# A change to a kernel

A Trainium2 kernel in raw Bass. Each change is traced through the code before it is run; then its result is given, and at the end why.

## The inputs

From the reference program:

~~~python
D_MODEL = 1024
BATCH = 1
SEQ = 512
DEPTH = 2
N_A = DEPTH // 2
N_B = DEPTH - N_A
POOL_WINDOWS = (2, 4, 8, 16)
POOL_GROUP = D_MODEL // len(POOL_WINDOWS)
N_HEADS = 16
HEAD_DIM = 64
N_KV_GROUPS = 4
HEADS_PER_GROUP = N_HEADS // N_KV_GROUPS
CMP_STRIDE = 16
CMP_LEN = 2 * CMP_STRIDE
CMP_HIDDEN = 128
SLC_BLOCK = 64
N_SELECT = 16
WINDOW = 512
Q_BLOCK = 64
N_BRANCH = 3
ROPE_THETA = 500000.0
ROT_DIM = HEAD_DIM // 4
D_FF = 2816
CONV_W = 3
PLE_DIM = 256
EPS = 1e-6
NEG = -1e30
FORCE_SCORE = 1e4
N_Q_HEADS = 8
N_KV_HEADS = 2
GROUP = N_Q_HEADS // N_KV_HEADS
WINDOW_2 = 128
ATTN_BLOCK = WINDOW_2
Q_WIDTH = N_Q_HEADS * HEAD_DIM
KV_WIDTH = N_KV_HEADS * HEAD_DIM
NUM_BUCKETS = 32
MAX_DISTANCE = 128
CONV_CHANNELS = D_MODEL // 2
CONV_WIDTH = 31
EVEN_IN = Q_WIDTH + 2 * KV_WIDTH + 2 * CONV_CHANNELS
EVEN_CAT = Q_WIDTH + CONV_CHANNELS
LRU_WIDTH = D_MODEL
LRU_HEADS = 8
LRU_BLOCK = LRU_WIDTH // LRU_HEADS
LRU_CONV_WIDTH = 4
RG_LRU_C = 8.0
RMS_EPS = 1e-6
LN_EPS = 1e-5
def setup_inputs(seed=0):
    out = dict(first_inputs(seed))
    for name, value in second_inputs(seed + 1).items():
        if name != "x":
            out[name + "_2"] = value
    return out
def setup_inputs(seed=0):
    import zlib
    import numpy as np
    out = dict(_drawn_inputs(seed))
    spreads = {}
    factors = {'norm_kv': 4.431,
     'cmp_pos_k': 8.0,
     'ffn_conv_b': 2.669,
     'norm_ple': 5.079,
     'norm_ffn1_2': 4.685,
     'norm_mix_2': 3.375,
     'norm_ffn2_2': 5.568,
     'attn_sinks_2': 27.675,
     'conv_ln_g_2': 22.066,
     'conv_ln_b_2': 22.727,
     'gate_a_b_2': 47.764,
     'gate_x_b_2': 31.503,
     'norm_final_2': 22.041,
     'conv_b_b_2': 8.0,
     'lru_conv_b_2': 4.387,
     'rel_bias_2': 3.17}
    for name, (base, spread) in spreads.items():
        noise = np.random.default_rng([zlib.crc32(name.encode()), seed]).standard_normal(out[name].shape)
        drawn = base * np.exp(spread * noise) if base else spread * noise
        out[name] = jnp.asarray(drawn.astype(out[name].dtype))
    for name, factor in factors.items():
        out[name] = (out[name] * factor).astype(out[name].dtype)
    return out
~~~

## The kernel

This version passes the check below. Parts that the changes do not touch are left out, as marked.

~~~python
from contextlib import ExitStack
import concourse.bass as bass
import numpy as np
from concourse import mybir
F32 = mybir.dt.float32
F32R = mybir.dt.float32r
BF16 = mybir.dt.bfloat16
I32 = mybir.dt.int32
ALU = mybir.AluOpType
ACT = mybir.ActivationFunctionType
AX = mybir.AxisListType.X
P = 128
T = 512
NT = T // P
D = 1024
ND = D // P
DFF = 2816
NF = DFF // P
# ... lines 19 to 31 left out
TAPS = 31
PAD = 3
CC = 4
# ... lines 35 to 64 left out
J0, TILES, SEGS_BEFORE = {}, [], [0]
for _name, _jobs, _tiles, _segs in STAGES:
    J0[_name] = len(TILES)
# ... lines 68 to 73 left out
PREPS = ["start", "up0", "ple0", "kv", "up1", "ple1", "final1", "up2", "mixe", "up3", "up4", "mixo", "up5", "final2"]
GAIN = {"up0": "ffn0", "ple0": "ple0", "kv": "kv", "up1": "ffn1", "ple1": "ple1", "up2": "ffn2", "mixe": "mixe",
        "up3": "ffn3", "up4": "ffn4", "mixo": "mixo", "up5": "ffn5"}
PREP_OF = {n: i for i, n in enumerate(PREPS)}
# ... lines 78 to 85 left out
FREE0, _at = {}, 4
for _name, _, _, _ in STAGES:
    FREE0[_name] = _at
    _at += ACC_READS[_name.rstrip("0123456789")]
STAGE_ORDER = []
for _name, _, _, _ in STAGES:
# ... lines 92 to 97 left out
NEXT_PREP = {"pool": "up0", "down0": "ple0", "ple0": "kv", "wout0": "up1", "down1": "ple1", "ple1": "final1",
# ... lines 99 to 104 left out
ROPE_FREE = [FREE0["kproj"] + 5 + _r for _r in range(4)] + [None] + [FREE0["qproj"] + 1 + _r for _r in range(8)]
# ... lines 106 to 108 left out
UNIT_ORDER_ACT = (("exp", 0), ("exp", 1), ("keep", 1), ("exp", 2), ("scale", 3), ("exp", 3), ("keep", 3))
UNIT_ORDER_DVE = (("peak", 0), ("keep", 0), ("negate", 0), ("peak", 1), ("factor", 0), ("negate", 1), ("factor", 1),
                  ("scale", 0), ("peak", 2), ("scale", 1), ("negate", 2), ("keep", 2), ("scale", 2), ("peak", 3),
                  ("negate", 3))
UNITS = 2 * NH
LAM_STEPS = 18
E_SCALED0, E_TURNED0, E_PV0, E_EXP0, E_KEPT_A0, E_FAC0 = 3 * UNITS, 4 * UNITS, 4 * UNITS, 4 * UNITS, 2 * UNITS, 2 * UNITS
def unit(u):
    c, half, b = u // 4, u // 2 % 2, u % 2
# ... lines 118 to 126 stand in the diff
        for i in range(n):
            body(i)
def build(nc, a, stop_after=None):
    with ExitStack() as ctx:
        def sb(name, shape, dt=F32, to=ctx):
            return to.enter_context(nc.sbuf_tensor(name, shape, dt))
        def sem(name):
            return ctx.enter_context(nc.semaphore(name))
# ... lines 135 to 138 left out
        h_hi = sb("h_hi", [P, ND, T], F32R)
# ... lines 140 to 145 left out
        sq = sb("sq", [P, T])
        sq_sum = sb("sq_sum", [P, T])
        taps_in = sb("taps_in", [P, 2, PAD + T])
# ... lines 149 to 223 left out
        bank = [ctx.enter_context(nc.psum_tensor(f"bank{i}", [P, T], F32)) for i in range(8)]
        STAT, CONV_A, CONV_G, MISC = 4, 5, 6, 7
        scratch = nc.dram_tensor("diag_scratch", [8 * (BLOCK_F + 1)], F32, kind="Internal")
        x_loaded, vec_loaded = sem("x_loaded"), sem("vec_loaded")
# ... lines 228 to 231 left out
        seg_done = sem("seg_done")
        acc_free = sem("acc_free")
        x_ready = sem("x_ready")
        h_hi_done, h_lo_done = sem("h_hi_done"), sem("h_lo_done")
        sq_done, sq_added = sem("sq_done"), sem("sq_added")
        stat_done, root_done, rs_done = sem("stat_done"), sem("root_done"), sem("rs_done")
        seeded, tapped, silu_done, hid_done = sem("seeded"), sem("tapped"), sem("silu_done"), sem("hid_done")
# ... lines 239 to 264 left out
        def col(name, m):
            at = VC[name] + m
            return vec[:, at:at + 1] if isinstance(at, int) else vec[:, bass.ds(at, 1)]
# ... lines 268 to 273 left out
        def _(sp):
            sp.dma_start(x[:], a["x"]).then_inc(x_loaded, 16)
# ... lines 276 to 292 left out
            for stage in enabled:
                if stage in J0:
                    load_all(stage)
                if stage in ("down0", "down1"):
                    l = int(stage[-1])
                    sp.wait_ge(hid_done, NF * (l + 1))
                    sp.dma_start(taps_in[:, :, PAD:], a["p"][l]).then_inc(p_loaded, 16)
# ... lines 300 to 311 left out
                if stage == "ein":
                    sp.wait_ge(seg_done, SEG0["ein"])
# ... lines 314 to 329 left out
            else:
                sp.wait_ge(x_ready, x_before(NEXT_PREP[stop_after]) + ND)
# ... lines 332 to 334 left out
        def _(pe):
# ... lines 336 to 339 left out
            def tile_of(slot, n):
                return w_hi[slot][:, n * P:(n + 1) * P], w_lo[slot][:, n * P:(n + 1) * P]
            def stats(prep):
                n = PREP_OF[prep]
                if n == 0:
                    pe.wait_ge(const_set, 3)
                pe.wait_ge(sq_added, 9 * (n + 1))
# ... lines 347 to 353 stand in the diff
                        pe.wait_ge(w_lo_done, J0[stage] + f + 1)
                        for g in range(2):
                            pe.wait_ge(acc_free, FREE0[stage] + 2 * f + g - 3)
                            for k in range(ND):
                                if u == 0 and g == 0:
                                    pe.wait_ge(h_lo_done, H_COUNT[stage] + k + 1)
# ... lines 360 to 366 stand in the diff
                def body(i):
                    for u in range(4):
                        m, half, slot = 2 * i + u // 2, u % 2, (J0[stage] + u) % 2
                        pe.wait_ge(w_lo_done, J0[stage] + 4 * i + u + 1)
                        if half == 0:
                            pe.wait_ge(x_ready, x_before(nxt) + m - 1)
                        pe.wait_ge(act_lo_done, NF * n + HALF_F * (half + 1) + 1)
                        for k in range(HALF_F):
                            kk = half * HALF_F + k
                            mm = three(bank[u // 2][:], *tile_of(slot, k), act_hi[:, kk], act_lo[:, kk],
                                       kk == 0, kk == NF - 1)
                        mm.then_inc(seg_done, 1)
                pairs(pe, ND // 2, body)
            def ple(l):
                stage = f"ple{l}"
                stats(stage)
                def body(i):
                    for u in range(2):
                        m, slot = 2 * i + u, (J0[stage] + u) % 2
                        pe.wait_ge(w_lo_done, J0[stage] + m + 1)
                        pe.wait_ge(acc_free, FREE0[stage] + 2 * m - 3)
                        for k in range(ND):
                            if u == 0:
                                pe.wait_ge(h_lo_done, H_COUNT[stage] + k + 1)
                            mm = three(bank[2 * u][:], *tile_of(slot, k), h_hi[:, k], h_lo[:, k], k == 0, k == ND - 1)
                        mm.then_inc(seg_done, 1)
                        pe.wait_ge(acc_free, FREE0[stage] + 2 * m - 2)
                        pe.wait_ge(p_lo_done, 2 * (l + 1))
                        for k in range(2):
                            mm = three(bank[2 * u + 1][:], *tile_of(slot, ND + k), p_hi[:, k], p_lo[:, k], k == 0, k == 1)
                        mm.then_inc(seg_done, 1)
                pairs(pe, ND // 2, body)
            def dense(stage, q, hi, lo, ready, base, residual=None, after=None):
                j = J0[stage] + q
                pe.wait_ge(w_lo_done, j + 1)
                for g in range(2):
                    n = 2 * q + g
                    if residual is None:
                        pe.wait_ge(acc_free, FREE0[stage] + n - 3)
                    elif n >= 4:
                        pe.wait_ge(x_ready, x_before(residual) + n - 3)
# ... lines 408 to 411 left out
                    mm.then_inc(seg_done, 1)
# ... lines 413 to 425 left out
            def pool():
                stats("start")
                pe.wait_ge(w_lo_done, 1)
                for m in range(ND):
                    if m >= 4:
                        pe.wait_ge(x_ready, m - 3)
# ... lines 432 to 436 left out
                    mm.then_inc(seg_done, 1)
            def attention_inputs():
# ... lines 439 to 444 left out
                for q in range(2):
                    j = J0["vproj"] + q
                    pe.wait_ge(w_lo_done, j + 1)
                    for kk in range(4):
                        k = 4 * q + kk
                        for t in range(NT):
                            if k == 0:
                                pe.wait_ge(acc_free, FREE0["vproj"] + t - 3)
# ... lines 453 to 456 left out
                            if k == ND - 1 or (k == 3 and t == NT - 1):
                                mm.then_inc(seg_done, 1)
# ... lines 459 to 463 left out
                pe.wait_ge(acc_free, FREE0["gates"] - 1)
# ... lines 465 to 503 left out
            def attention():
# ... lines 505 to 557 left out
                for u in range(UNITS + 3):
                    now, back = u < UNITS, 2 <= u < UNITS + 2
# ... lines 560 to 641 left out
            def odd():
# ... lines 643 to 647 left out
                for c in range(ND):
                    for g in range(2):
                        n = 2 * c + g
                        if n < 4:
                            pe.wait_ge(acc_free, FREE0["lgate"] + n - 3)
# ... lines 653 to 655 left out
                        three(bank[n % 4][:], *tile_of(j % 2, g * ND + c), r_hi[:, c], r_lo[:, c], True, True)\
                            .then_inc(seg_done, 1)
# ... lines 658 to 660 left out
            for stage in enabled:
# ... lines 662 to 689 left out
                elif stage == "wout2":
                    pe.wait_ge(acc_free, FREE0["ogate"] + ND)
# ... lines 692 to 694 left out
        def _(act):
            def split_w(j, count=None, segs=None):
                if j >= n_jobs:
                    return
                act.wait_ge(w_loaded[j % 2], 16 * (j // 2 + 1) if count is None else count)
                if j >= 2:
                    act.wait_ge(seg_done, SEGS_BEFORE[j - 1] if segs is None else segs)
                n = TILES[j] * P
                act.activation(w_hi[j % 2][:, 0:n], w_raw[j % 2][:, 0:n], ACT.Copy).then_inc(w_hi_done, 1)
            def wait_apart(s, count):
                act.wait_ge(s, count)
                if not isinstance(count, int):
                    act.wait_ge(const_set, 3)
            def root(prep):
                n = PREP_OF[prep]
                act.wait_ge(stat_done, n + 1)
                act.activation(rs[:], bank[STAT][:], ACT.Sqrt, bias=eps[:, 0:1], scale=1.0 / D).then_inc(root_done, 1)
            def prepare(prep, m):
                n = PREP_OF[prep]
                if n == 0:
                    if m == 0:
                        act.wait_ge(x_loaded, 16)
                else:
                    if not isinstance(m, int):
                        act.wait_ge(sq_added, 9 * n + m + 1)
                    wait_apart(x_ready, x_before(prep) + m + 1)
                if prep in GAIN:
                    act.activation(h_hi[:, m], x[:, m], ACT.Copy, scale=col(GAIN[prep], m)).then_inc(h_hi_done, 1)
                if isinstance(m, int):
                    act.wait_ge(sq_added, 9 * n + m + 1)
                act.activation(sq[:], x[:, m], ACT.Square).then_inc(sq_done, 1)
# ... lines 726 to 746 stand in the diff
                pairs(act, NF // 2, body)
            def glu_up(n):
                stage = f"up{n}"
                n0, j0, s0 = n * NF, J0[stage], SEG0[stage]
                def body(i):
                    for u in range(2):
# ... lines 753 to 758 stand in the diff
                        act.wait_ge(hid_done, n0 + f)
# ... lines 760 to 766 stand in the diff
                def body(i):
                    for u in range(4):
                        q, j = 4 * i + u, j0 + u
                        if isinstance(i, int):
                            split_w(j0 + q + 1)
                        else:
                            split_w(j + 1, 16 * ((j + 1) // 2 + 1) + 32 * i, s0 + q)
                        if u % 2 == 1:
                            prepare(nxt, 2 * i + u // 2)
                pairs(act, ND // 2, body)
            def ple(l):
                stage = f"ple{l}"
                j0, s0 = J0[stage], SEG0[stage]
                act.wait_ge(p_loaded, 16 * (l + 1))
                for k in range(2):
                    act.activation(p_hi[:, k], taps_in[:, k, PAD:], ACT.Copy).then_inc(p_hi_done, 1)
                root(stage)
                def body(i):
                    for u in range(2):
                        m, j = 2 * i + u, j0 + u
                        if isinstance(i, int):
                            split_w(j0 + m + 1)
                        else:
# ... lines 790 to 798 stand in the diff
                for m in range(ND):
                    prepare("start", m)
                split_w(0)
                root("start")
            def pool():
                split_w(1)
                for m in range(ND):
                    act.wait_ge(pool_step, POOL_U[m // 2])
                    act.activation(h_hi[:, m], pool_u[:, m // 2 % 2, m % 2], ACT.Copy).then_inc(pool_hi_done, 1)
                act.wait_ge(seg_done, ND)
                for m in range(ND):
                    prepare("up0", m)
            def attention_inputs():
                for m in range(ND):
                    act.activation(o_hi[:, m], x[:, m], ACT.Copy, scale=col("mix1", m)).then_inc(h2_hi_done, 1)
                root("kv")
# ... lines 815 to 820 left out
                act.wait_ge(acc_free, FREE0["gates"] + 2)
                act.activation(gates[:], gates[:], ACT.Sigmoid).then_inc(gates_done, 1)
                act.wait_ge(cmp_mm, 2)
                act.activation(cpos_b[:], bank[STAT][:, 256:258], ACT.Copy).then_inc(cmp_act, 1)
# ... lines 825 to 836 left out
            def attention():
# ... lines 838 to 844 left out
                def scale_last(u):
                    to = probs[u % 3][:, 6 * P:10 * P]
                    act.wait_ge(fac_done, 2 * u + 2)
                    act.activation(to, to, ACT.Copy, scale=stat4[:, u % 2, 3, 3:4]).then_inc(scaled_a, 1)
                def keep(u, kb):
# ... lines 850 to 852 left out
                    act.activation(hid[:, 1, kb * P:T], bank[5][:, kb * P:T], ACT.Copy).then_inc(kept_a, 1)
                def keep_o(c):
                    act.wait_ge(pv_done, 16 * (c + 1))
                    act.activation(o_hi[:, c], bank[6 + c % 2][:], ACT.Copy).then_inc(o_hi_done, 1)
# ... lines 857 to 859 left out
                for u in range(UNITS + 2):
                    now, back = u < UNITS, u >= 2
# ... lines 862 to 877 left out
            def residual(stage):
                nxt = NEXT_PREP[stage]
# ... lines 880 to 883 left out
            def even():
                root("mixe")
                for c in range(6):
                    split_w(J0["ein"] + c + 1)
                    if c < 4:
                        act.wait_ge(acc_free, FREE0["ein"] + 2 * c + 2)
                        act.activation(taps_in[:, c % 2, PAD:], taps_in[:, c % 2, PAD:], ACT.Sigmoid).then_inc(glu_sig, 1)
                        act.wait_ge(glu_done, c + 1)
                        act.activation(cy[:, c], glu[:, c, TAPS - 1:], ACT.Identity, bias=col("cb_b", c),
                                       scale=col("cb_w", (TAPS - 1) * CC + c)).then_inc(y_seed, 1)
# ... lines 894 to 904 left out
                for u in range(8):
                    if u + 1 < 8:
                        exps(u + 1)
                    for t in range(NT):
# ... lines 909 to 913 left out
                        act.activation(hid[:, t % 2, cols], bank[4 + t % 2][:, cols], ACT.Copy).then_inc(kept_a, 1)
                    if u % 2 == 1:
                        r = u // 2
                        act.wait_ge(pv_done, E_PV0 + 4 * u + 4)
                        act.activation(e_hi[:, r], bank[6 + r % 2][:], ACT.Copy).then_inc(o_hi_done, 1)
                for c in range(CC):
# ... lines 920 to 922 left out
                    act.activation(sq[:], cy[:, c], ACT.Square).then_inc(ln_sq, 1)
                act.wait_ge(ln_mm, 2)
                act.activation(silu_g[:], bank[STAT][:], ACT.Sqrt, bias=eps[:, 1:2], scale=1.0 / (CC * P)).then_inc(ln_act, 1)
                for c in range(CC):
                    act.wait_ge(ln_vec, CC + 2 + c)
                    act.activation(cy[:, c], cy[:, c], ACT.Silu, bias=col("ln_b", c), scale=col("ln_g", c)).then_inc(ln_act, 1)
                for c in range(CC):
                    act.wait_ge(ln_act, 2 + c)
                    act.activation(e_hi[:, CC + c], cy[:, c], ACT.Copy).then_inc(ln_hi, 1)
            def odd():
                act.wait_ge(lam_vec, 1)
                act.activation(lt[:, 1], lt[:, 0], ACT.Exp, scale=-1.0).then_inc(lam_act, 1)
                root("mixo")
                for q in range(4):
                    split_w(J0["rec"] + q + 1)
                    for g in range(2):
                        c = 2 * q + g
                        act.wait_ge(acc_free, FREE0["rec"] + c + 1)
                        act.activation(rc[:, c], taps_in[:, g, PAD:], ACT.Identity, bias=col("lru_b", c),
                                       scale=col("lru_w", 3 * ND + c)).then_inc(r_seed, 1)
                        act.wait_ge(r_tap, 3 * c + 3)
                        act.activation(r_hi[:, c], rc[:, c], ACT.Copy).then_inc(rc_hi, 1)
                split_w(J0["lgate"] + 1)
                for c in range(ND):
                    for g, (to, bias) in enumerate(((ra, "ga_b"), (ri, "gx_b"))):
                        act.wait_ge(seg_done, SEG0["lgate"] + 2 * c + g + 1)
                        act.activation(to[:, c], bank[(2 * c + g) % 4][:], ACT.Sigmoid, bias=col(bias, c)).then_inc(g_sig, 1)
# ... lines 950 to 952 left out
                def factors(hh):
                    for k in range(4):
# ... lines 955 to 957 left out
                        act.activation(expv[:, k], ra[:, c], ACT.Exp, scale=sp8[:, c:c + 1]).then_inc(lru_act, 1)
                    for k in range(4):
                        c = 4 * hh + k
                        act.wait_ge(lru_act, 12 * hh + k + 1)
                        act.activation(ra[:, c], ra[:, c], ACT.Tanh, scale=sp4[:, c:c + 1]).then_inc(lru_act, 1)
# ... lines 963 to 967 left out
                def gate_chunk(c):
                    act.wait_ge(acc_free, FREE0["ogate"] + c + 1)
                    act.activation(taps_in[:, c % 2, PAD:], taps_in[:, c % 2, PAD:], ACT.Gelu_apprx_tanh)\
                        .then_inc(gel_done, 1)
                    act.wait_ge(y_done, c + 1)
                    act.activation(r_hi[:, c], hid[:, c % 2], ACT.Copy).then_inc(y_hi, 1)
                factors(0)
                factors(1)
                for c in range(ND):
                    if c % 2 == 0 and c < 6:
                        split_w(J0["ogate"] + 2 + c // 2)
                    gate_chunk(c)
            for stage in enabled:
                if stage == "pool":
# ... lines 982 to 991 stand in the diff
                elif stage.startswith("ple"):
                    ple(int(stage[3:]))
                elif stage == "kproj":
                    attention_inputs()
                elif stage == "attn":
                    attention()
                elif stage == "final1":
                    root("final1")
                    for m in range(ND):
                        prepare("up2", m)
                elif stage == "final2":
                    root("final2")
# ... lines 1004 to 1010 left out
        def _(dve):
            def split_w(j, count=None):
                if j >= n_jobs:
                    return
                dve.wait_ge(w_hi_done, j + 1 if count is None else count)
                n = TILES[j] * P
                dve.tensor_tensor(w_lo[j % 2][:, 0:n], w_raw[j % 2][:, 0:n], w_hi[j % 2][:, 0:n].bitcast(F32),
                                  ALU.subtract).then_inc(w_lo_done, 1)
            def norm_factors(prep):
                n = PREP_OF[prep]
                dve.wait_ge(root_done, n + 1)
                dve.reciprocal(rs[:], rs[:]).then_inc(rs_done, 1)
                dve.wait_ge(rs_done, n + 1)
            def split_x(prep, m):
                dve.wait_ge(h_hi_done, H_COUNT[prep] + m + 1)
                dve.scalar_tensor_tensor(out=h_lo[:, m], in0=x[:, m], scalar=col(GAIN[prep], m),
                                         in1=h_hi[:, m].bitcast(F32), op0=ALU.mult, op1=ALU.subtract).then_inc(h_lo_done, 1)
            def add_to_x(prep, m, acc, factor):
                dve.scalar_tensor_tensor(out=x[:, m], in0=acc, scalar=factor, in1=x[:, m], op0=ALU.mult,
                                         op1=ALU.add).then_inc(x_ready, 1)
                dve.wait_ge(x_ready, x_before(prep) + m + 1)
            def start():
# ... lines 1033 to 1035 left out
                dve.memset(taps_in[:], 0.0).then_inc(acc_free, 1)
# ... lines 1037 to 1040 left out
                dve.wait_ge(x_loaded, 16)
# ... lines 1042 to 1044 left out
            def pool():
# ... lines 1046 to 1049 left out
                for g, w in enumerate(POOL_WINDOWS):
                    pair = pool_h[:, 2 * g:2 * g + 2]
                    cur = pair
                    for s in range(g + 1):
                        dve.wait_ge(pool_step, step)
                        to = pool_w[s % 2]
                        dve.tensor_tensor(to[:, :, CS:], cur[:, :, CS:], cur[:, :, CS - 2 ** s:CS - 2 ** s + T], ALU.add)\
# ... lines 1057 to 1066 left out
                    for k in range(2):
                        m = 2 * g + k
                        dve.wait_ge(pool_hi_done, m + 1)
                        dve.tensor_tensor(h_lo[:, m], pool_u[:, g % 2, k], h_hi[:, m].bitcast(F32), ALU.subtract)\
                            .then_inc(pool_lo_done, 1)
                split_w(1)
                for m in range(ND):
                    dve.wait_ge(seg_done, m + 1)
                    add_to_x("up0", m, bank[m % 4][:], col("pool_scale", m))
                for m in range(ND):
                    split_x("up0", m)
# ... lines 1078 to 1100 stand in the diff
                        dve.wait_ge(hid_done, n0 + f + 1)
                pairs(dve, NF // 2, body)
            def glu_up(n):
                stage = f"up{n}"
                n0, j0, s0 = n * NF, J0[stage], SEG0[stage]
                def body(i):
# ... lines 1107 to 1112 stand in the diff
                        dve.wait_ge(act_lo_done, n0 + f)
                        dve.tensor_tensor(hid[:, u], bank[2 * u + 1][:], rs[:], ALU.mult).then_inc(acc_free, 1)
# ... lines 1115 to 1121 stand in the diff
                factor = 1.0 if n < 2 else 0.5
                def body(i):
                    for u in range(4):
                        q = 4 * i + u
                        split_w(j0 + u + 1 if not isinstance(i, int) else j0 + q + 1, j0 + q + 2)
                        if u % 2 == 1:
                            m = 2 * i + u // 2
                            dve.wait_ge(seg_done, s0 + q + 1)
                            add_to_x(nxt, m, bank[u // 2][:], factor)
                            if nxt in GAIN:
                                split_x(nxt, m)
                pairs(dve, ND // 2, body)
            def ple(l):
                stage, nxt = f"ple{l}", NEXT_PREP[f"ple{l}"]
                j0, s0 = J0[stage], SEG0[stage]
                for k in range(2):
                    dve.wait_ge(p_hi_done, 2 * l + k + 1)
                    dve.tensor_tensor(p_lo[:, k], taps_in[:, k, PAD:], p_hi[:, k].bitcast(F32), ALU.subtract)\
                        .then_inc(p_lo_done, 1)
                norm_factors(stage)
                def body(i):
                    for u in range(2):
                        m = 2 * i + u
                        split_w(j0 + u + 1 if not isinstance(i, int) else j0 + m + 1, j0 + m + 2)
                        dve.wait_ge(seg_done, s0 + 2 * m + 1)
                        dve.tensor_tensor(ple_t[:, u], bank[2 * u][:], rs[:], ALU.mult).then_inc(acc_free, 1)
                        dve.wait_ge(seg_done, s0 + 2 * m + 2)
                        dve.wait_ge(sig_done, ND * l + m + 1)
# ... lines 1150 to 1159 stand in the diff
                if r < 5:
                    dve.tensor_tensor(hid[:, r % 2], acc, rs[:], ALU.mult).then_inc(acc_free, 1)
                else:
                    dve.scalar_tensor_tensor(out=hid[:, r % 2], in0=acc, scalar=QK_SCALE, in1=rs[:], op0=ALU.mult,
                                             op1=ALU.mult).then_inc(acc_free, 1)
            def rope_end(r, out):
                dve.wait_ge(rot_done, r + 1)
# ... lines 1167 to 1176 left out
                if r == 4:
                    for half in range(2):
                        rows = slice(half * HD, (half + 1) * HD)
                        ins = dve.tensor_tensor(out[rows, :, half, 0:NCMP], t[rows, half::2], c[rows, half::2, 0:NCMP],
                                                ALU.add)
                        ins.then_inc(roped if half else kvc_done, 1)
                else:
                    dve.tensor_tensor(out, t, c, ALU.add).then_inc(roped, 1)
            def attention_inputs():
                norm_factors("kv")
                dve.memset(taps_in[:, :, PAD:], 0.0).then_inc(cmp_vec, 1)
# ... lines 1188 to 1197 left out
                dve.tensor_scalar(ang[1][:], ang[0][:], col("freq", 0), None, ALU.mult).then_inc(trig_step, 1)
                dve.wait_ge(trig_step, 3)
                dve.tensor_scalar(ang[0][:], ang[1][:], 1.0 / TWO_PI, MAGIC, ALU.mult, ALU.add).then_inc(trig_step, 1)
                dve.wait_ge(trig_step, 4)
                dve.tensor_scalar(ang[0][:], ang[0][:], -MAGIC, None, ALU.add).then_inc(trig_step, 1)
                for i, c in enumerate((C1, C2, C3)):
                    dve.wait_ge(trig_step, 5 + i)
                    dve.scalar_tensor_tensor(out=ang[2 if i == 2 else 1][:], in0=ang[0][:], scalar=-c, in1=ang[1][:],
                                             op0=ALU.mult, op1=ALU.add).then_inc(trig_step, 1)
# ... lines 1207 to 1211 left out
                dve.scalar_tensor_tensor(out=ang[3][:], in0=ang[2][:], scalar=np.pi / 2, in1=ang[0][:], op0=ALU.add,
                                         op1=ALU.add).then_inc(trig_step, 1)
# ... lines 1214 to 1216 left out
                for q in range(4):
                    for n in (2 * q, 2 * q + 1):
                        dve.wait_ge(seg_done, SEG0["kproj"] + n + 1)
# ... lines 1220 to 1239 left out
                for t in range(NT):
                    dve.wait_ge(seg_done, SEG0["vproj"] + t + 2)
                    dve.tensor_scalar(vsw[:, t], bank[t][:], rs_col[:, t:t + 1], None, ALU.mult).then_inc(acc_free, 1)
                dve.wait_ge(seg_done, SEG0["gates"] + 1)
                dve.tensor_copy(sq[0:3 * NH], bank[2][0:3 * NH]).then_inc(acc_free, 1)
                split_w(J0["qproj"])
                dve.wait_ge(seg_done, SEG0["gates"] + 2)
# ... lines 1247 to 1252 left out
                for n in range(2 * 4):
                    if n % 2 == 0 and n:
                        split_w(J0["qproj"] + n // 2 + 1)
                    dve.wait_ge(seg_done, SEG0["qproj"] + n + 1)
# ... lines 1257 to 1335 left out
            def scale(u, t):
# ... lines 1337 to 1348 left out
            def residual(stage):
                nxt = NEXT_PREP[stage]
# ... lines 1351 to 1362 left out
            def even():
# ... lines 1364 to 1396 left out
                def conv_taps(first, end):
                    for i in range(first, end):
                        c, tap = todo[i]
# ... lines 1400 to 1425 left out
                for u in range(8):
# ... lines 1427 to 1430 left out
                    dve.tensor_tensor(st[:, 2], st[:, 2], st[:, 0], ALU.add).then_inc(fac_done, 1)
# ... lines 1432 to 1443 left out
                for c in range(CC):
                    dve.scalar_tensor_tensor(out=cy[:, c], in0=bank[STAT][:], scalar=-1.0 / (CC * P), in1=cy[:, c],
                                             op0=ALU.mult, op1=ALU.add).then_inc(ln_vec, 1)
# ... lines 1447 to 1454 left out
            def odd():
# ... lines 1456 to 1479 left out
                for q in range(4):
                    split_w(J0["rec"] + q + 1)
                    for c in (2 * q, 2 * q + 1):
                        dve.wait_ge(seg_done, SEG0["rec"] + c + 1)
                        src = taps_in[:, c % 2]
                        dve.tensor_tensor(src[:, PAD:], bank[c % 4][:], rs[:], ALU.mult).then_inc(acc_free, 1)
                        dve.wait_ge(r_seed, c + 1)
                        for i, tap in enumerate((2, 1, 0)):
                            if i:
                                dve.wait_ge(r_tap, 3 * c + i)
                            dve.scalar_tensor_tensor(out=rc[:, c], in0=src[:, tap:tap + T], scalar=col("lru_w", tap * ND + c),
                                                     in1=rc[:, c], op0=ALU.mult, op1=ALU.add).then_inc(r_tap, 1)
# ... lines 1492 to 1495 left out
                for hh in range(2):
# ... lines 1497 to 1501 left out
                    for k in range(4):
# ... lines 1503 to 1505 left out
                        dve.tensor_scalar(expv[:, k], expv[:, k], 1.0, None, ALU.add).then_inc(lru_vec, 1)
# ... lines 1507 to 1512 left out
                        dve.tensor_scalar(ra[:, c], expv[:, k], -1.0, 1.0, ALU.mult, ALU.add).then_inc(lru_vec, 1)
                        dve.wait_ge(lru_vec, n + 5)
                        dve.tensor_tensor_scan(rc[:, c], ra[:, c], ri[:, c], 0.0, ALU.mult, ALU.add).then_inc(lru_vec, 1)
                for c in range(ND):
                    if c % 2 == 0 and c < 6:
                        split_w(J0["ogate"] + 2 + c // 2)
                    dve.wait_ge(seg_done, SEG0["ogate"] + c + 1)
                    dve.tensor_tensor(taps_in[:, c % 2, PAD:], bank[c % 4][:], rs[:], ALU.mult).then_inc(acc_free, 1)
                    dve.wait_ge(gel_done, c + 1)
                    dve.wait_ge(lru_vec, 56)
                    dve.tensor_tensor(hid[:, c % 2], taps_in[:, c % 2, PAD:], rc[:, c], ALU.mult).then_inc(y_done, 1)
                    dve.wait_ge(y_hi, c + 1)
                    dve.tensor_tensor(r_lo[:, c], hid[:, c % 2], r_hi[:, c].bitcast(F32), ALU.subtract).then_inc(y_lo, 1)
            for stage in enabled:
                if stage == "pool":
# ... lines 1528 to 1537 stand in the diff
                elif stage.startswith("ple"):
                    ple(int(stage[3:]))
                elif stage == "kproj":
                    attention_inputs()
                elif stage == "attn":
                    attention()
                elif stage == "final1":
                    final("final1", "final1", x_ready, x_before("up2"))
                    for m in range(ND):
                        split_x("up2", m)
# ... lines 1548 to 1556 left out
        def _(pool):
            def clear(prep):
                n = PREP_OF[prep]
                if n:
                    pool.wait_ge(stat_done, n)
                pool.memset(sq_sum[:], 0.0).then_inc(sq_added, 1)
            def add(prep, m):
                n = PREP_OF[prep]
                pool.wait_ge(sq_done, ND * n + m + 1)
                pool.wait_ge(sq_added, 9 * n + m + 1)
                pool.tensor_tensor(sq_sum[:], sq_sum[:], sq[:], ALU.add).then_inc(sq_added, 1)
# ... lines 1568 to 1571 left out
            def split_hidden(n):
                def body(i):
                    for u in range(2):
                        f = 2 * i + u
                        pool.wait_ge(act_hi_done, NF * n + f + 1)
                        pool.tensor_tensor(act_lo[:, f], hid[:, u], act_hi[:, f].bitcast(F32), ALU.subtract)\
                            .then_inc(act_lo_done, 1)
                pairs(pool, NF // 2, body)
            def down(n):
                prep = NEXT_PREP[f"down{n}"]
# ... lines 1582 to 1595 left out
            def layer_norm_sums():
                pool.wait_ge(y_tap, 2 * (TAPS - 1) * 2)
                pool.tensor_copy(sq[:], cy[:, 0]).then_inc(ln_add, 1)
                for c in range(1, CC):
                    pool.wait_ge(ln_add, c)
                    pool.tensor_tensor(sq[:], sq[:], cy[:, c], ALU.add).then_inc(ln_add, 1)
                for c in range(CC):
                    pool.wait_ge(ln_sq, c + 1)
                    if c == 0:
                        pool.tensor_copy(sq_sum[:], sq[:]).then_inc(ln_add, 1)
                    else:
                        pool.wait_ge(ln_add, 4 + c)
                        pool.tensor_tensor(sq_sum[:], sq_sum[:], sq[:], ALU.add).then_inc(ln_add, 1)
# ... lines 1609 to 1661 left out
def interleaved(a, b):
    t = np.stack([tiles(a), tiles(b)], 1)
    n, _, p, k, m = t.shape
# ... lines 1665 to 1752 left out
~~~

## The check

Each version is built for the chip and then run in the instruction-level simulator with its race detector on. The run must end, and the outputs must be finite and agree with the reference within bounds. A version can fail by a data race, a semaphore race, a deadlock, NaN or inf, wrong values, a read of memory that it has not written, or a refusal by the build. The simulator fills memory that was never written with NaN and refuses most reads of bytes that still belong to an earlier tile. The race detector takes semaphore waits and drains, with what follows from them, as order. Queue order serves between TensorE's matmuls and transposes, except in the row-tile case below; on another engine it does not order a compute instruction's write after an earlier compute instruction's read, whatever the distance. It also counts as data races, when nothing orders them, two engines on one PSUM bank and 32-partition quadrant, reads included; two matmuls from different row tiles of one tiling mode into one bank and quadrant; and two Pool instructions in which different Q7 cores both read or both write the same 16 partitions, the cores being counted from each operand's start partition. A wait on an engine's compute instruction covers its earlier compute instructions. Most reads of SBUF or PSUM bytes last written under another tensor's name are refused, padding included.

## Change 1, to the kernel above

~~~diff
--- before.py
+++ after.py
@@ -118,9 +118,11 @@
     return c, half, b, 2 * (c // 4) + half, 2 * c + half
 def x_before(prep):
     return ND * (PREP_OF[prep] - 1)
-def pairs(eng, n, body):
+def pairs(eng, n, body, peel=0):
     if n > 2:
-        with eng.Fori(0, n - 1) as i:
+        for i in range(peel):
+            body(i)
+        with eng.Fori(peel, n - 1) as i:
             body(i)
         body(n - 1)
     else:
@@ -347,7 +349,6 @@
                 pe.matmul(bank[STAT][:], ones[:], sq_sum[:], start=True, stop=True).then_inc(stat_done, 1)
             def up(n):
                 stage = f"up{n}"
-                stats(stage)
                 def body(i):
                     for u in range(2):
                         f, slot = 2 * i + u, (J0[stage] + u) % 2
@@ -360,7 +361,9 @@
                                 mm = three(bank[2 * u + g][:], *tile_of(slot, g * ND + k), h_hi[:, k], h_lo[:, k],
                                            k == 0, k == ND - 1)
                             mm.then_inc(seg_done, 1)
-                pairs(pe, NF // 2, body)
+                            if isinstance(i, int) and 2 * f + g == 0:
+                                stats(stage)
+                pairs(pe, NF // 2, body, peel=1)
             def down(n):
                 stage, nxt = f"down{n}", NEXT_PREP[f"down{n}"]
                 pe.wait_ge(acc_free, FREE0[stage])
@@ -726,21 +729,22 @@
             def conv_up(l):
                 stage = f"up{l}"
                 n0, j0, s0 = l * NF, J0[stage], SEG0[stage]
+                split_w(j0 + 1)
+                root(stage)
                 def body(i):
                     for u in range(2):
-                        f, j = 2 * i + u, j0 + u
-                        if isinstance(i, int):
-                            split_w(j0 + f + 1)
-                        else:
-                            split_w(j + 1, 16 * ((j + 1) // 2 + 1) + 16 * i, s0 + 2 * f)
-                        for g in range(2):
-                            if g == 0:
-                                act.wait_ge(hid_done, n0 + f)
-                            wait_apart(acc_free, FREE0[stage] + 2 * f + g + 1)
+                        f, j = 2 * i + u, j0 + u + 2
+                        if not isinstance(i, int):
+                            split_w(j, 16 * (j // 2 + 1) + 16 * i, s0 + 2 * f + 2)
+                        elif f < NF - 1:
+                            split_w(j0 + f + 2)
+                        act.wait_ge(hid_done, n0 + f)
+                        for g in (1, 0):
+                            wait_apart(acc_free, FREE0[stage] + 2 * f + 2)
                             act.activation(bank[CONV_A + g][:], taps_in[:, g, PAD:], ACT.Identity,
                                            bias=col(f"conv{l}_b", g * NF + f), scale=col(f"conv{l}_2", g * NF + f))\
                                 .then_inc(seeded, 1)
-                        act.wait_ge(tapped, 4 * (n0 + f) + 4)
+                        act.wait_ge(tapped, 4 * (n0 + f) + 3)
                         act.activation(silu_g[:], bank[CONV_G][:], ACT.Silu).then_inc(silu_done, 1)
                         wait_apart(hid_done, n0 + f + 1)
                         act.activation(act_hi[:, f], hid[:, u], ACT.Copy).then_inc(act_hi_done, 1)
@@ -753,6 +757,8 @@
                         f, j = 2 * i + u, j0 + u
                         if isinstance(i, int):
                             split_w(j0 + f + 1)
+                            if f == 0:
+                                root(stage)
                         else:
                             split_w(j + 1, 16 * ((j + 1) // 2 + 1) + 16 * i, s0 + 2 * f)
                         act.wait_ge(acc_free, FREE0[stage] + 2 * f + 1)
@@ -760,7 +766,7 @@
                         act.activation(silu_g[:], taps_in[:, u, PAD:], ACT.Silu).then_inc(silu_done, 1)
                         wait_apart(hid_done, n0 + f + 1)
                         act.activation(act_hi[:, f], hid[:, u], ACT.Copy).then_inc(act_hi_done, 1)
-                pairs(act, NF // 2, body)
+                pairs(act, NF // 2, body, peel=1)
             def down(n):
                 stage, nxt = f"down{n}", NEXT_PREP[f"down{n}"]
                 j0, s0 = J0[stage], SEG0[stage]
@@ -790,9 +796,8 @@
                             split_w(j + 1, 16 * ((j + 1) // 2 + 1) + 16 * i, s0 + 2 * m)
                         act.wait_ge(acc_free, FREE0[stage] + 2 * m + 1)
                         act.activation(ple_t[:, u], ple_t[:, u], ACT.Sigmoid).then_inc(sig_done, 1)
+                        prepare(NEXT_PREP[stage], m)
                 pairs(act, ND // 2, body)
-                for m in range(ND):
-                    prepare(NEXT_PREP[stage], m)
             def start():
                 act.wait_ge(const_set, 3)
                 act.wait_ge(vec_loaded, 48)
@@ -982,10 +987,8 @@
                     start()
                     pool()
                 elif stage in ("up0", "up1"):
-                    root(stage)
                     conv_up(int(stage[2:]))
                 elif stage.startswith("up"):
-                    root(stage)
                     glu_up(int(stage[2:]))
                 elif stage.startswith("down"):
                     down(int(stage[4:]))
@@ -1078,23 +1081,26 @@
             def conv_up(l):
                 stage = f"up{l}"
                 n0, j0, s0 = l * NF, J0[stage], SEG0[stage]
+                split_w(j0 + 1)
+                norm_factors(stage)
                 def body(i):
                     for u in range(2):
                         f = 2 * i + u
-                        split_w(j0 + u + 1 if not isinstance(i, int) else j0 + f + 1, j0 + f + 2)
                         for g in range(2):
                             dve.wait_ge(seg_done, s0 + 2 * f + g + 1)
                             dve.tensor_tensor(taps_in[:, g, PAD:], bank[2 * u + g][:], rs[:], ALU.mult).then_inc(acc_free, 1)
-                        for tap in (1, 0):
-                            for g in range(2):
-                                if tap == 1:
-                                    dve.wait_ge(seeded, 2 * (n0 + f) + g + 1)
-                                else:
-                                    dve.wait_ge(tapped, 4 * (n0 + f) + g + 1)
-                                acc, back = bank[CONV_A + g][:], 2 - tap
-                                dve.scalar_tensor_tensor(out=acc, in0=taps_in[:, g, PAD - back:PAD - back + T],
-                                                         scalar=col(f"conv{l}_{tap}", g * NF + f), in1=acc,
-                                                         op0=ALU.mult, op1=ALU.add).then_inc(tapped, 1)
+                        if not isinstance(i, int) or f < NF - 1:
+                            split_w(j0 + u + 2 if not isinstance(i, int) else j0 + f + 2, j0 + f + 3)
+                        for n, (tap, g) in enumerate(((1, 1), (1, 0), (0, 1), (0, 0))):
+                            if tap == 1:
+                                dve.wait_ge(seeded, 2 * (n0 + f) + n + 1)
+                            else:
+                                dve.wait_ge(tapped, 4 * (n0 + f) + n - 1)
+                            acc, back = bank[CONV_A + g][:], 2 - tap
+                            dve.scalar_tensor_tensor(out=acc, in0=taps_in[:, g, PAD - back:PAD - back + T],
+                                                     scalar=col(f"conv{l}_{tap}", g * NF + f), in1=acc,
+                                                     op0=ALU.mult, op1=ALU.add).then_inc(tapped, 1)
+                        dve.wait_ge(tapped, 4 * (n0 + f) + 4)
                         dve.wait_ge(silu_done, n0 + f + 1)
                         dve.wait_ge(act_lo_done, n0 + f)
                         dve.tensor_tensor(hid[:, u], bank[CONV_A][:], silu_g[:], ALU.mult).then_inc(hid_done, 1)
@@ -1107,6 +1113,8 @@
                     for u in range(2):
                         f = 2 * i + u
                         split_w(j0 + u + 1 if not isinstance(i, int) else j0 + f + 1, j0 + f + 2)
+                        if isinstance(i, int) and f == 0:
+                            norm_factors(stage)
                         dve.wait_ge(seg_done, s0 + 2 * f + 1)
                         dve.tensor_tensor(taps_in[:, u, PAD:], bank[2 * u][:], rs[:], ALU.mult).then_inc(acc_free, 1)
                         dve.wait_ge(seg_done, s0 + 2 * f + 2)
@@ -1115,7 +1123,7 @@
                         dve.wait_ge(acc_free, FREE0[stage] + 2 * f + 2)
                         dve.wait_ge(silu_done, n0 + f + 1)
                         dve.tensor_tensor(hid[:, u], hid[:, u], silu_g[:], ALU.mult).then_inc(hid_done, 1)
-                pairs(dve, NF // 2, body)
+                pairs(dve, NF // 2, body, peel=1)
             def down(n):
                 stage, nxt = f"down{n}", NEXT_PREP[f"down{n}"]
                 j0, s0 = J0[stage], SEG0[stage]
@@ -1150,10 +1158,9 @@
                         dve.tensor_tensor(ple_t[:, u], bank[2 * u + 1][:], ple_t[:, u], ALU.mult).then_inc(acc_free, 1)
                         dve.wait_ge(acc_free, FREE0[stage] + 2 * m + 2)
                         add_to_x(nxt, m, ple_t[:, u], 1.0)
+                        if nxt in GAIN:
+                            split_x(nxt, m)
                 pairs(dve, ND // 2, body)
-                if nxt in GAIN:
-                    for m in range(ND):
-                        split_x(nxt, m)
             def rope_start(r, acc):
                 if r >= 2:
                     dve.wait_ge(roped, r - 1)
@@ -1528,10 +1535,8 @@
                     start()
                     pool()
                 elif stage in ("up0", "up1"):
-                    norm_factors(stage)
                     conv_up(int(stage[2:]))
                 elif stage.startswith("up"):
-                    norm_factors(stage)
                     glu_up(int(stage[2:]))
                 elif stage.startswith("down"):
                     down(int(stage[4:]))
~~~

### Trace

1. Hunks in diff order.
 - `pairs` gains `peel`: the first trips can run with int i, and Fori starts at `peel`.
 - PE `up`: `stats(stage)` moves from before the loop to just after the first segment (f=0, g=0). It touches bank 4 (STAT) and stat_done; peel=1.
 - ACT `conv_up`: `split_w(j0 + 1)` is hoisted, and `root` moves in from the dispatch, behind it. Weight splits run two tiles ahead, seeding order becomes g=1 then g=0, and Silu waits on 4F+3. It touches w_hi, rs, banks 5 and 6, seeded, tapped.
 - ACT `glu_up`: `root` moves after the first split; peel=1.
 - ACT `ple`: `prepare(NEXT_PREP[stage], m)` moves into the loop. It touches h_hi[:, m], sq, h_hi_done, sq_done.
 - ACT dispatch loses its two `root(stage)` calls.
 - DVE `conv_up`: norm_factors moves in from the dispatch, the split moves, the tap order changes, and a wait for 4F+4 is added.
 - DVE `glu_up`: norm_factors moves inside f == 0; peel=1.
 - DVE `ple`: `split_x(nxt, m)` moves into the loop. It touches h_lo[:, m], h_lo_done.
 - DVE dispatch loses its norm_factors calls.

2. `pairs`, n = NF // 2 = 11, peel=1: body(0), Fori 1..9, body(10). With peel=0 it is as before. For n > 2 every trip is covered once.

3. Can PE `up` stall? At f=0, g=0 PE waits w_lo_done J0+1, acc_free FREE0-3 and h_lo_done for each k, none of which needs the new rs. It then raises seg_done and enters stats, which waits `sq_added, 9 * (n + 1)`; those squares come from the preceding stage's prepares. ACT `root` waits stat_done n+1, which this stats supplies. Before that, ACT's `split_w(j0 + 1)` waits seg_done SEGS_BEFORE[j0], the end of job j0-1, already issued in the preceding stage. DVE's split waits w_hi_done j0+2, from that ACT split. No cycle. Since `isinstance(i, int)` holds at f=0 only in the peeled trip, stats runs once per stage: body(10) has 2f+g ≥ 40.

4. Do the conv weight splits name the right tile? Int f=0 splits j0+2, waiting SEGS_BEFORE[j0+1] = s0+2, after job j0 (the last user of that slot). Symbolic, i=5, u=1: f=11, real job j0+13, slot parity (j0+3)%2 = (j0+13)%2. The load count 16*((j0+3)//2+1)+80 equals 16*((j0+13)//2+1). The seg wait s0+24 is twelve jobs, through j0+11, the slot's previous owner. Last: f=20 splits j0+22, the next stage's first job; f=21 skips on both engines. DVE counts j0+f+3 match a one-based count for job j0+f+2. The arithmetic holds.

5. Does DVE issue its split late enough to block PE? At f, DVE first takes segments 2f+1 and 2f+2, then splits j0+f+2. PE at f+1 needs j0+f+1's split, made in the previous trip (or hoisted). ACT splits j0+f+2 before its seeds, after s0+2f+2. Nothing here waits on later work.

6. Conv taps, F = n0+f. ACT seeds g=1 (2F+1), then g=0 (2F+2). DVE n=0 (g=1) waits 2F+1, n=1 (g=0) waits 2F+2, n=2 (tap 0, g=1) waits tapped 4F+1, n=3 waits 4F+2. So each accumulation on a bank follows the prior one on that bank. Silu's 4F+3 covers n=2, hence both taps of CONV_G; the instruction still running, n=3, uses bank 5, not bank 6. The PSUM page puts collisions at bank × quadrant, so different banks are safe. `dve.wait_ge(tapped, 4 * (n0 + f) + 4)` precedes the hid multiply's read of bank 5 and the next overwrite of taps_in. ACT's next seeds wait `hid_done, n0 + f`, after those reads. ACT's seed reads of taps_in precede the next DVE write through the seeded wait. All closed.

7. `glu_up`: at f=0 ACT does split_w(j0+1), then root; DVE does split_w, then norm_factors, then reads rs. PE's first segment releases stats as in step 3. Job j0+1's slot needs only job j0-1 done. Closes.

8. Now `ple`. PE body for every m reads all of h_hi and h_lo: `for k in range(ND): ... three(bank[2 * u][:], *tile_of(slot, k), h_hi[:, k], h_lo[:, k], ...)`. So tile m=1, and every tile to m=7, still reads h_hi[:, 0]. NEXT_PREP has "ple0": "kv", and GAIN contains "kv", so `prepare("kv", m)` performs `act.activation(h_hi[:, m], x[:, m], ACT.Copy, scale=col(GAIN[prep], m))`. At m=0 this writes h_hi[:, 0] inside the loop. Is it held until PE has finished the stage?

9. Waits in front of that write at m=0: the split of j0+1 (earlier jobs only), acc_free FREE0+1 (DVE's read of m=0's first segment), sq_added 9n+1 in the symbolic case (Pool's clear), and x_ready x_before(kv)+1 through `wait_apart`. x_ready for m=0 follows seg_done s0+2, the m=0 segments. None needs s0+3, the m=1 segment. On the PE side, m=1 waits w_lo_done j0+2, acc_free FREE0-1 (before this stage's increments), and, as u=1, no h_lo_done. So PE's read of h_hi[:, 0] for m=1 and ACT's write have no path between them in either direction. Previously the prepares followed the whole loop, where the last x_ready needed every segment.

10. Later tiles: DVE `split_x("kv", 0)` also rewrites h_lo[:, 0] at m=0, by `dve.wait_ge(h_hi_done, H_COUNT[prep] + m + 1)`, again with no wait for PE's m=1 read. PE at m=3 waits acc_free FREE0+3, DVE's first increment at m=1, which follows split_x(0) in DVE's stream; that tile therefore certainly multiplies kv-scaled column 0. The values of ple0 are wrong too, but the unordered pair at m=1 is met earlier.

11. ple1: next prep is "final1", absent from GAIN, so only sq is touched; sq_added 9n+m+1 guards its reuse. Pool's `clear` waits `stat_done, n`, given by the ple stats at the stage's start. No deadlock: ACT needs x_ready from DVE's add, which comes before DVE's wait for h_hi_done. Pool's ple lines are left out.

12. Weighing: the up stages hold together, and ple0 is reached. There h_hi[:, 0] and h_lo[:, 0] are overwritten while PE's remaining tiles still use them. The unordered access is present on every schedule and precedes any output comparison. Wrong values rank second. The forecast is a data race on h_hi between ACT or DVE and TensorE.

Verdict before the run: it fails with a data race (chance of passing: 3 in 100).

### Result

The version failed with a data race.

~~~text
RaceCondition: Single-core race (core 0)
WRITE(h_hi) without proper synchronization with prior op READ(h_hi) which is PE instruction #1668, but this WRITE is only synchronized with PE instructions through #1665.
Prior Instruction I-1412 :  PE Matmult out=[dt.float32@bank2_set:[[512, 128], [1, 512]]] in=[dt.float32r@h_hi_set:[[4096, 128], [1, 512]], dt.float32r@w_lo0_set:[[2048, 128], [1, 128]]] start_tensor_calc=False stop_tensor_calc=False tile_size=(128, 128) tile_position=(0, 0) 
Current Instruction I-9202 : ACT Activation out=[dt.float32r@h_hi_set:R[Activation_tmp_9200][[4096, 128], [1, 512]]] in=[dt.float32@x_set:R[Activation_tmp_9192][[4096, 128], [1, 512]], 0, dt.float32@vec_set:R[Activation_tmp_9198][[681, 128], [1, 1]], 0] func=ActivationFunctionType.Copy  update:S[h_hi_done]++1
  Fi
~~~

## Trying a fix

Steps 8 to 10 found it: I-9202 is the gained copy, I-1412 a later ple0 read on bank2; ACT covers PE only to #1665, not #1668. Both gained writes must follow the loop. Hoisted `up` matmuls likewise lost the x_ready cover: down3's m=6 reads bank 0.

~~~diff
--- before.py
+++ after.py
@@ -350,4 +350,5 @@
             def up(n):
                 stage = f"up{n}"
+                pe.wait_ge(x_ready, x_before(stage) + ND)
                 def body(i):
                     for u in range(2):
@@ -713,5 +714,5 @@
                 act.wait_ge(stat_done, n + 1)
                 act.activation(rs[:], bank[STAT][:], ACT.Sqrt, bias=eps[:, 0:1], scale=1.0 / D).then_inc(root_done, 1)
-            def prepare(prep, m):
+            def prepare(prep, m, gained=True):
                 n = PREP_OF[prep]
                 if n == 0:
@@ -722,5 +723,5 @@
                         act.wait_ge(sq_added, 9 * n + m + 1)
                     wait_apart(x_ready, x_before(prep) + m + 1)
-                if prep in GAIN:
+                if gained and prep in GAIN:
                     act.activation(h_hi[:, m], x[:, m], ACT.Copy, scale=col(GAIN[prep], m)).then_inc(h_hi_done, 1)
                 if isinstance(m, int):
@@ -797,6 +798,10 @@
                         act.wait_ge(acc_free, FREE0[stage] + 2 * m + 1)
                         act.activation(ple_t[:, u], ple_t[:, u], ACT.Sigmoid).then_inc(sig_done, 1)
-                        prepare(NEXT_PREP[stage], m)
+                        prepare(NEXT_PREP[stage], m, False)
                 pairs(act, ND // 2, body)
+                nxt = NEXT_PREP[stage]
+                if nxt in GAIN:
+                    for m in range(ND):
+                        act.activation(h_hi[:, m], x[:, m], ACT.Copy, scale=col(GAIN[nxt], m)).then_inc(h_hi_done, 1)
             def start():
                 act.wait_ge(const_set, 3)
@@ -1159,7 +1164,8 @@
                         dve.wait_ge(acc_free, FREE0[stage] + 2 * m + 2)
                         add_to_x(nxt, m, ple_t[:, u], 1.0)
-                        if nxt in GAIN:
-                            split_x(nxt, m)
                 pairs(dve, ND // 2, body)
+                if nxt in GAIN:
+                    for m in range(ND):
+                        split_x(nxt, m)
             def rope_start(r, acc):
                 if r >= 2:
~~~

ACT's last in-loop x_ready wait follows every ple0 segment, so the later h_hi and h_lo writes are ordered after PE's reads; squares stay in the loop and their counts are unchanged. The new PE wait needs only `x_ready` increments from the stage before, so it closes no cycle. The left-out Pool lines and a hidden fault in the reordered convolution remain the risks, but the printed counts favour a pass. Chance of passing: 84 in 100.

The patched version passed the check.

The pass bears out ordering both rescalings after the loop; it was not run on a chip. That cures the race; of the ple0 work that the change moved into the loop, only the squares stay there. The PE wait over-orders: "lost the x_ready cover" is false for down3's m=6. `w_lo_done` already follows DVE's q=15 split, made after that read. In `up4`, after down3, it holds the start of the first segment for all adds, where before only its later matmuls waited for the last ones, through `h_lo_done`. For up stages that follow a `residual` stage, DVE's lines are left out, so the print does not show whether they need the wait. The stage named for I-1412 is likely, not printed.

## Why change 1 failed

The rule comes from the code and the check: an overwrite of what another engine reads needs a wait covering the last earlier read, and every ple tile reads every column of `h_hi` and `h_lo`. Before the change ACT's finished loop protected `h_hi`: its m=7 wait, acc_free FREE0+15, follows the last segment that reads it. `h_lo` followed through h_hi_done.

A chip would be harmed: by the code, later ple0 tiles multiply columns already rescaled for "kv" (not run).

The trace in hindsight. Steps 8 and 9 decided it.

Step 9 credits the wrong guard in "the last x_ready needed every segment". That is true of the count, but the old `prepare("kv", 0)` waited only for x_before + 1.

Step 4 is false in "Int f=0": `conv_up` has no peel, so its first trip is symbolic, with seg wait s0+2; its int trips are f=20 and 21.

Step 12 is loose in "on h_hi between ACT or DVE": here only ACT writes `h_hi`; DVE's unordered write is to `h_lo`.

The second fault, wrong values in ple0, is gone by the code from the patched version, which rescales after the stage's loop. Its pass settles the doubts over the up stages' reordering for the check, with the added PE wait in place. Pool's ple lines in step 11 were left out.

To carry over. When the preparation of the next stage moves into a loop, check whether each trip still reads the whole buffer that one column's preparation overwrites. Find the wait that covers the last trip's read, not just that of the current tile.
